# Modulated block with bidirectional SSD scan, spatial gating unit and convolutional FFN

A Trainium2 kernel in Tile, and a series of changes to it. Each change is traced through the code, then its result is given.

The kernel processes 1152 tokens as nine chunks of 128 and runs its token projections as three matmuls per 128-row weight block, with weights and activations split into high and low F32R parts. `decays` turns the softplus step sizes into running sums `acst`, a per-token bias `nb` equal to `lndt - acst`, and state weights `wst`, and it sends the running sums to `acs_scr` in DRAM. For each head pair, `ssd_loads` broadcasts those sums into tile `R`, `mstage` adds `nb`, clamps the exponent at 60, applies `Exp` and multiplies by the masked `CB`, and `main` takes the resulting weights. Semaphores follow from the tracked reads and writes of each tile, while `tc.high_priority` and the order of the closures shape the schedule.

## The inputs

The reference program's inputs, by name, type and shape:

~~~text
x_prompt: float32 [1, 128, 1024]
x_sample: float32 [1, 1024, 1024]
state_ssd_fwd: float32 [1, 1, 32, 64, 128]
state_ssd_bwd: float32 [1, 1, 32, 64, 128]
c: float32 [1, 1024]
c_ctx: float32 [1024]
w_mod: float32 [1, 1024, 6144]
b_mod: float32 [1, 6144]
norm_mix_pre: float32 [1, 1024]
norm_mix_post: float32 [1, 1024]
norm_ffn_pre: float32 [1, 1024]
norm_ffn_post: float32 [1, 1024]
w_in: float32 [1, 1024, 9280]
ssd_conv_w: float32 [1, 3, 3072]
ssd_conv_b: float32 [1, 3072]
ssd_a_log: float32 [1, 2, 32]
ssd_dt_bias: float32 [1, 2, 32]
ssd_d: float32 [1, 32]
ssd_norm: float32 [1, 2048]
sgu_norm_w: float32 [1, 1024]
sgu_norm_b: float32 [1, 1024]
sgu_w: float32 [1, 8, 128, 128]
sgu_b: float32 [1, 8, 128]
w_branch_ssd: float32 [1, 2048, 1024]
w_branch_sgu: float32 [1, 1024, 1024]
w_out: float32 [1, 1024, 1024]
ffn_w_up: float32 [1, 1024, 5632]
ffn_conv_w: float32 [1, 3, 3, 5632]
ffn_conv_b: float32 [1, 5632]
ffn_w_down: float32 [1, 2816, 1024]
~~~

## The kernel

This version passes the check below. Parts that the changes do not touch are left out, as marked.

~~~python
import concourse.bass as bass
import concourse.tile as tile
from concourse import mybir
F32 = mybir.dt.float32
F32R = mybir.dt.float32r
AF = mybir.ActivationFunctionType
ALU = mybir.AluOpType
AX = mybir.AxisListType
PSUM = bass.MemoryType.PSUM
DRAM = bass.MemoryType.DRAM
EPS = 1e-6
T = 1152
NL = 1024
NC = 9
NTB = 3
TB = 384
GW = T + 1
NFF = 22
P_G1, P_G2, P_BM, P_C = 0, 8, 16, 64
P_CW, P_CB, P_D, P_SN = 80, 152, 176, 192
P_DT, P_AL, P_LW, P_LB = 208, 209, 210, 218
P_PM, P_PF = 226, 234
NPAR = 242
P_FW, P_FB = 0, 396
MT_DT, MT_U, MT_B, MT_C, MT_X, MT_Z, MT_GA, MT_GB = 0, 1, 9, 13, 17, 33, 49, 57
NGATE = [1, 1, 1, 0, 1, 1, 1, 0, 1, 1, 1, 0, 1, 1, 1, 0, 0]
NACT = 4
NXM, NWM, GBUF = 4, 10, 7
LAG0 = 12
LASTK = 4
P_SCAN, P_HT, P_MOD, P_DECAY = 50, 100, 200, 200
def gcol(t):
    return t if t < NL else t + 1
def segs(t0, t1):
    out = []
    if t0 < NL:
        out.append((t0, min(t1, NL), 0))
    if t1 > NL:
        out.append((max(t0, NL), t1, 1))
    return out
class Weights:
    def __init__(self, nc, pool, plan, ahead_load=3):
        self.nc, self.pool, self.plan = nc, pool, plan
        self.raw, self.parts, self.room = {}, {}, {}
        self.nl = self.ns = self.nu = 0
        self.al = ahead_load
    def _load(self):
        src = self.plan[self.nl]
        w = self.pool.tile([128, 512], F32, tag="wr", name=f"wr{self.nl}", bufs=3)
        self.nc.sync.dma_start(w if len(src.shape) == 2 else w.rearrange("p (k m) -> p k m", m=src.shape[2]), src)
        self.raw[self.nl] = w
        self.nl += 1
    def _split(self):
        i = self.ns
        w = self.raw.pop(i)
        if i in self.room:
            hi, lo = self.room[i]()
        else:
            hi = self.pool.tile([128, 512], F32R, tag="wh", name=f"wh{i}", bufs=4)
            lo = self.pool.tile([128, 512], F32R, tag="wl", name=f"wl{i}", bufs=4)
        self.nc.scalar.copy(hi, w)
        self.nc.vector.tensor_tensor(lo, w, hi.bitcast(F32), op=ALU.subtract)
        self.parts[i] = (hi, lo)
        self.ns += 1
    def advance(self, n):
        for _ in range(n):
            if self.ns < len(self.plan):
                while self.nl <= self.ns:
                    self._load()
                self._split()
            while self.nl < min(self.ns + self.al, len(self.plan)):
                self._load()
    def take(self, n):
        out = []
        for _ in range(n):
            while self.ns <= self.nu:
                self.advance(1)
            out.append(self.parts.pop(self.nu))
            self.nu += 1
        return out
def body(tc, A, O):
    nc = tc.nc
    V, S, PE, SP, GP = nc.vector, nc.scalar, nc.tensor, nc.sync, nc.gpsimd
    RT = "right"
    def pool(name, bufs=1, **kw):
        if kw.get("space") != DRAM:
            kw["reuse_waits"] = "tile"
        cm = tc.tile_pool(name=name, bufs=bufs, **kw)
        return cm, cm.__enter__()
    def close(*cms):
        for cm in cms:
            cm.__exit__(None, None, None)
# ... lines 93 to 96 left out
    acs_scr = dr.tile([16, 2, 2, NC, 128], F32, name="acs_scr")
    ysgu_scr = dr.tile([8, 128, T], F32, name="ysgu_scr")
    yssd_scr = dr.tile([16, 128, GW], F32, name="yssd_scr")
    ga_scr = dr.tile([8, 128, T], F32, name="ga_scr")
    gb_scr = dr.tile([8, 128, T], F32, name="gb_scr")
    x1_scr = dr.tile([NC, 128, 1024], F32, name="x1_scr")
    g_scr = dr.tile([NFF, 128, T], F32, name="g_scr")
    gate_scr = dr.tile([4, 1024], F32, name="gate_scr")
    par = cp.tile([128, NPAR], F32, name="par")
    SP.dma_start(par, A["par"])
    cst = cp.tile([128, 4, 128], F32, name="cst")
    SP.dma_start(cst, A["cst"])
    ident, Lo, Up, ones = (cst[:, i, :] for i in range(4))
    mhalf = cp.tile([128, 1], F32, name="mhalf")
    GP.memset(mhalf, -0.5)
    epst = cp.tile([128, 1], F32, name="epst")
    GP.memset(epst, EPS)
    ssq = cp.tile([128, T], F32, name="ssq")
    modc = cp.tile([128, 48, 2], F32, name="modc")
# ... lines 116 to 131 left out
    def both(mts):
        return [A["w_in"][mt, :, 4 * i:4 * i + 4] for mt in mts for i in range(2)]
# ... lines 134 to 162 left out
    W = Weights(nc, wp, plan)
    def mod_load(tile_, b, chs=(0, 1)):
        hs = {}
        for ch in chs:
            for r in range(2):
                hs[ch, r] = tile_(f"wmod{b}{ch}{r}").rearrange("p (k m) -> p k m", k=4)
                SP.dma_start(hs[ch, r], A["w_mod"][b, ch, r])
        return hs
    class cond:
        pass
    def cond_cols(pool_):
        cond.cs = pool_.tile([128, 8, 32], F32, name="cs")
        V.memset(cond.cs, 0.0)
        S.activation(cond.cs[:, :, 0:2], par[:, P_C:P_C + 16].rearrange("p (k s) -> p k s", s=2), AF.Silu)
    def mod_block(tile_, ps, b, hs):
        chs = sorted({ch for ch, _ in hs})
        for i, ch in enumerate(chs):
            for r in range(2):
                for j in range(4):
                    PE.matmul(ps[32 * j:32 * j + 32, 256 * i:256 * i + 256], lhsT=cond.cs[:, 4 * r + j, :], rhs=hs[ch, r][:, j, :],
                              start=r == 0, stop=r == 1, tile_position=(0, 32 * j))
        n = 256 * len(chs)
        row = tile_(f"modrow{b}{chs[0]}")[:, :n]
        S.copy(row, ps[:, :n])
        return row, 4 * b + 2 * chs[0], n // 128
    def mod_cols(tile_, ps, pt, b, hs, goff=None):
        row, c0, n = mod_block(tile_, ps, b, hs)
        for i in range(n):
            PE.transpose(pt[:, 128 * i:128 * i + 128], row[:, 128 * i:128 * i + 128], ident)
        m = modc[:, c0:c0 + n, :]
        V.tensor_reduce(m, pt[:, :128 * n].rearrange("p (i j s) -> p i s j", i=n, j=4)[:, :, 0:2, :], axis=AX.X, op=ALU.add)
        V.tensor_tensor(m, m, par[:, P_BM + c0:P_BM + c0 + n].unsqueeze(2).to_broadcast([128, n, 2]), op=ALU.add)
        if goff is not None:
            o = goff + c0 % 8
            V.scalar_tensor_tensor(m, m, 1.0, par[:, o:o + n].unsqueeze(2).to_broadcast([128, n, 2]), op0=ALU.add, op1=ALU.mult)
    def mod_dot(wt, junk, cc, m):
        for s in range(2):
            V.scalar_tensor_tensor(junk if s == 0 else wt, wt, 1.0, cc[:, s, :], op0=ALU.mult, op1=ALU.mult,
                                   accum_out=modc[:, m, s:s + 1])
    def mod_finish(c0, w=None, one=0.0):
        m = modc[:, c0:c0 + 8, :]
        V.tensor_tensor(m, m, par[:, P_BM + c0:P_BM + c0 + 8].unsqueeze(2).to_broadcast([128, 8, 2]), op=ALU.add)
        if w is not None:
            V.scalar_tensor_tensor(m, m, one, par[:, w:w + 8].unsqueeze(2).to_broadcast([128, 8, 2]), op0=ALU.add, op1=ALU.mult)
    def mod_rows(ps, room, gi, c0):
        PE.transpose(ps[:16, :128], modc[:, c0:c0 + 8, :].rearrange("p k s -> p (k s)"), ident)
        row = room[:16, :128]
        S.copy(row, ps[:16, :128])
        for s in range(2):
            SP.dma_start(gate_scr[2 * gi + s:2 * gi + s + 1, :].rearrange("o (k m) -> (o k) m", m=128), row[s:16:2, :])
    hh = hp.tile([128, 8, T], F32R, tag="hh", name="hh")
    hl = hp.tile([128, 8, T], F32R, tag="hl", name="hl")
    def rstd(x, n):
        V.tensor_scalar(x, x, 1.0 / n, EPS, op0=ALU.mult, op1=ALU.add)
        GP.tensor_tensor(x, x, mhalf.to_broadcast([128, x.shape[1]]), op=ALU.pow)
    def queue_behind(later, earlier):
        tc.add_manual_dep(later.ins, earlier.ins.name,
                          mybir.DependencyInfo(mybir.DependencyClass.NoSync, mybir.DependencyReason.DATA), reason="order")
    def build_hT(f, ps, hh, hl, t0, xs, ks, seg_shift, seg_scale):
# ... lines 222 to 224 left out
        for j, k in enumerate(ks):
            for i, x in enumerate(xs):
                PE.transpose(pv[:, j, 128 * i:128 * i + 128], x[:, 128 * k:128 * k + 128], ident)
        for j, k in enumerate(ks):
            for a, b, s in segs(t0, t0 + n):
                S.activation(fv[:, j, a - t0:b - t0], pv[:, j, a - t0:b - t0], AF.Identity,
                             scale=modc[:, 8 * seg_scale + k, s:s + 1], bias=modc[:, 8 * seg_shift + k, s:s + 1])
        hi, lo = (h[:, ks[0]:ks[0] + nk, t0:t0 + n] for h in (hh, hl))
        V.tensor_copy(hi, fv)
        V.tensor_tensor(lo, fv, hi.bitcast(F32), op=ALU.subtract)
    def gemm_cm(ps, parts, kh, kl, cols, first=True, last=True):
        n = len(parts) * 4
        for k in range(n):
            wh, wl = (p.rearrange("p (k m) -> p k m", m=128)[:, k % 4, :] for p in parts[k // 4])
            xh, xl = kh[:, k, cols], kl[:, k, cols]
            PE.matmul(ps, lhsT=wh, rhs=xh, start=first and k == 0, stop=False)
            PE.matmul(ps, lhsT=wh, rhs=xl, start=False, stop=False)
            PE.matmul(ps, lhsT=wl, rhs=xh, start=False, stop=last and k == n - 1)
# ... lines 243 to 247 left out
    def tbank(name):
        return pt_.tile([128, 512], F32, tag="t", name=name)
    def gbank(name):
        return pg.tile([128, 512], F32, tag="g", name=name)
    sr_cm, spr = pool("ssdR", side=RT)
    pad = spr.tile([128, T + 3], F32, name="pad")
    V.memset(pad, 0.0)
    V.memset(ssq, 0.0)
    TD = 640
    xd = spr.tile([128, T], F32, tag="z", name="xd")[:, :TD]
# ... lines 258 to 260 left out
    rs = ap.tile([128, NC], F32, name="rs0")
    xt = [ap.tile([128, 1024], F32, tag="x", name=f"x{c}", bufs=9) for c in range(NC)]
    def mtile(name):
        if name.startswith("wmod"):
            return ap.tile([128, 1024], F32, tag="wmod", name=name, bufs=NWM)
        return ap.tile([128, 1024], F32, tag="modrow", name=name, bufs=1)
    def x_load(tb):
        for c in range(3 * tb, 3 * tb + 3):
            SP.dma_start(xt[c], A["x"][128 * c:128 * c + 128, :])
    def x_norm(tb):
        r = slice(3 * tb, 3 * tb + 3)
        for c in range(3 * tb, 3 * tb + 3):
            jk = ap.tile([128, 1024], F32, tag="xj", name=f"xj{c}", bufs=2)
            S.activation(jk, xt[c], AF.Square, accum_out=rs[:, c:c + 1])
        rstd(rs[:, r], 1024)
        for c in range(3 * tb, 3 * tb + 3):
            V.tensor_scalar(xt[c], xt[c], rs[:, c:c + 1], None, op0=ALU.mult)
    def hT0(tb, ks):
        for k in ks:
            f = ap.tile([128, TB], F32, tag="hf", name=f"hf{tb}{k}", bufs=2)
            build_hT(f, tbank(f"pht{tb}{k}"), hh, hl, TB * tb, xt[3 * tb:3 * tb + 3], [k], 0, 1)
    def pad_in(tb, ps):
        for t0, t1, s in segs(TB * tb, TB * tb + TB):
            S.copy(pad[:, gcol(t0) + 1:gcol(t0) + 1 + t1 - t0], ps[:, t0 - TB * tb:t1 - TB * tb])
    def quarter(tb, ps, part, kq):
        for k in (2 * kq, 2 * kq + 1):
            wh, wl = (p.rearrange("p (k m) -> p k m", m=128)[:, k % 4, :] for p in part)
            xh, xl = hh[:, k, TB * tb:TB * tb + TB], hl[:, k, TB * tb:TB * tb + TB]
            PE.matmul(ps, lhsT=wh, rhs=xh, start=k == 0, stop=False)
            PE.matmul(ps, lhsT=wh, rhs=xl, start=False, stop=False)
            PE.matmul(ps, lhsT=wl, rhs=xh, start=False, stop=k == 7)
    def mod_load0(kq):
        return {b: mod_load(mtile, b, (kq % 2,)) for b in (kq // 2, 2 + kq // 2)}
    def mod_cols0(kq, hs):
        for b in (kq // 2, 2 + kq // 2):
            bank = tbank(f"pm{b}{kq}")
            with tc.high_priority(offset=P_MOD):
                mod_cols(mtile, bank[:, :256], bank[:, 256:], b, hs[b], P_G1 if b >= 2 else None)
    mw = [None] * 4
# ... lines 300 to 307 left out
    pu = [[gbank(f"pu0{tb}")[:, :TB] for tb in range(NTB)],
          [p.tile([128, 512], F32, tag=t, name=f"pu1{t}")[:, :TB] for p, t in ((pyo, "yo"), (pyd, "yd"), (pst, "st"))]]
    parts = {}
    def start(kq, tbs):
        for tb in tbs:
            if kq == 0:
                x_norm(tb)
            with tc.high_priority(offset=P_HT):
                hT0(tb, (2 * kq, 2 * kq + 1))
            for i in range(2):
                quarter(tb, pu[i][tb], parts[kq // 2][i], kq)
            if kq == 3:
                for j in range(2):
                    lo, hi = max(TB * tb, TD * j), min(TB * tb + TB, (TD, T)[j])
                    if lo < hi:
                        r = slice(64 * j, 64 * j + 64)
                        S.activation(xd[r, lo - TD * j:hi - TD * j], pu[0][tb][r, lo - TB * tb:hi - TB * tb],
                                     AF.Identity, bias=par[r, P_DT:P_DT + 1])
                pad_in(tb, pu[1][tb])
    mod_cols0(0, mw[0])
# ... lines 328 to 341 left out
    def inproj(sink):
        parts = W.take(2)
        for tb in range(NTB):
            ps = gbank("gps")[:, :TB]
            gemm_cm(ps, parts, hh, hl, slice(TB * tb, TB * tb + TB))
            W.advance(1 if tb else 0)
            sink(tb, ps)
            yield
    pending = []
    def run_unit(u, step=None):
        gen, tails = u
        for _ in gen:
            if pending:
                pending.pop(0)()
            if step:
                step()
        while pending:
            pending.pop(0)()
        pending.extend(tails)
    k_cm, kp = pool("tok")
    nb = kp.tile([128, NC, 64], F32, name="nb")
    wst = kp.tile([128, NC, 64], F32, name="wst")
    cdk = kp.tile([128, 8, 2, 32], F32, name="cdk")
    sb_cm, spb = pool("ssdB")
    u_cm, up = pool("dt")
    lndt = up.tile([128, NC, 64], F32, name="lndt")
    def softplus():
        e = up.tile([128, TD], F32, tag="dte", name="dte")
        s2 = up.tile([128, TD], F32, name="dts2")
        pl = up.tile([128, TD], F32, name="dtp")
        S.activation(e, xd, AF.Abs)
        S.activation(e, e, AF.Exp, scale=-1.0)
        V.tensor_scalar(pl, e, 2.0, None, op0=ALU.add)
        V.reciprocal(pl, pl)
        V.tensor_tensor(e, e, pl, op=ALU.mult)
        S.activation(s2, e, AF.Square)
        V.tensor_scalar(pl, s2, 1.0 / 17, None, op0=ALU.mult)
        for n in range(7, 0, -1):
            V.scalar_tensor_tensor(pl, pl, 1.0 / (2 * n + 1), s2, op0=ALU.add, op1=ALU.mult)
        V.scalar_tensor_tensor(pl, pl, 1.0, e, op0=ALU.add, op1=ALU.mult)
        V.tensor_scalar(xd, xd, 0.0, None, op0=ALU.max)
        V.scalar_tensor_tensor(xd, pl, 2.0, xd, op0=ALU.mult, op1=ALU.add)
        acol = up.tile([128, 1], F32, name="acol")
        S.activation(acol, par[:, P_AL:P_AL + 1], AF.Exp)
        V.tensor_scalar(acol, acol, -1.0, None, op0=ALU.mult)
        V.tensor_scalar(xa, xd, acol, None, op0=ALU.mult)
    xa = up.tile([128, TD], F32, name="xa")
    dtt = up.tile([128, NC, 64], F32, name="dtt")
    adt = up.tile([128, NC, 64], F32, name="adt")
    acst = up.tile([128, NC, 64], F32, name="acst")
    tot = up.tile([128, NC, 64], F32, name="tot")
    def decays():
        for src, dst in ((xd, dtt), (xa, adt)):
            ps = tbank("pdt")
            for i in range(4):
                PE.transpose(ps[:, 128 * i:128 * i + 128], src[:, 128 * i:128 * i + 128], ident)
            pv = ps.rearrange("p (c m) -> p c m", m=128)
            S.copy(dst[:, 0:4, :], pv[:, :, 0:64])
            V.tensor_copy(dst[:, 5:9, :], pv[:, :, 64:128])
        ps = tbank("pdt4")
        for j, src in enumerate((xd, xa)):
            PE.transpose(ps[:, 128 * j:128 * j + 128], src[:, 512:640], ident)
        for j, dst in enumerate((dtt, adt)):
            V.tensor_copy(dst[:, 4, :], ps[:, 128 * j:128 * j + 64])
        for d in range(2):
            a_d = adt[:, :, 32 * d:32 * d + 32]
            for lhs, dst in (((Lo, Up)[d], acst), (ones, tot)):
                pv = tbank(f"pacs{d}")[:, :288].rearrange("p (c h) -> p c h", h=32)
                PE.matmul(pv, lhsT=lhs, rhs=a_d, start=True, stop=True)
                V.tensor_copy(dst[:, :, 32 * d:32 * d + 32], pv)
        rows = up.tile([64, NC, 128], F32, name="rows")
        for b in range(3):
            ps = tbank(f"prow{b}")
            for i in range(3):
                PE.transpose(ps[:64, 128 * i:128 * i + 128], acst[:, 3 * b + i, :], ident)
            V.tensor_copy(rows[:, 3 * b:3 * b + 3, :], ps[:64, :384].rearrange("p (c m) -> p c m", m=128))
        for d in range(2):
            for h in range(2):
                SP.dma_start(acs_scr[:, d, h], rows[32 * d + h:32 * d + 32:2, :, :])
        V.tensor_scalar(lndt, dtt, 1e-18, None, op0=ALU.max)
        S.activation(lndt, lndt, AF.Ln)
        V.tensor_tensor(nb, lndt, acst, op=ALU.subtract)
        V.tensor_tensor(wst, tot, acst, op=ALU.subtract)
        S.activation(wst, wst, AF.Exp)
        V.tensor_tensor(wst, wst, dtt, op=ALU.mult)
        S.activation(cdk[:, :, 0, :], tot[:, 0:8, 0:32], AF.Exp)
        for k in range(8):
            S.activation(cdk[:, k, 1, :], tot[:, 7 - k, 32:64], AF.Exp)
    groups, xq = {}, {}
    def silu(x, room=None):
        t = pad[:, 1:1 + x.shape[1]] if room is None else room
        S.activation(t, x, AF.Tanh)
        V.scalar_tensor_tensor(x, t, 1.0, x, op0=ALU.add, op1=ALU.mult)
        if room is None:
            GP.memset(pad[:, NL + 1:NL + 2], 0.0)
    V.tensor_scalar(par[:, P_CW:P_CB + 24], par[:, P_CW:P_CB + 24], 0.5, None, op0=ALU.mult)
    def conv_gen(dst, cch, inp=True):
        if inp:
            yield from inproj(pad_in)
        w = [par[:, P_CW + 24 * i + cch:P_CW + 24 * i + cch + 1] for i in range(3)]
        S.activation(dst, pad[:, 1:1 + GW], AF.Identity, scale=w[1], bias=par[:, P_CB + cch:P_CB + cch + 1])
        V.scalar_tensor_tensor(dst, pad[:, 0:GW], w[0], dst, op0=ALU.mult, op1=ALU.add)
        V.scalar_tensor_tensor(dst, pad[:, 2:2 + GW], w[2], dst, op0=ALU.mult, op1=ALU.add)
        silu(dst, None if inp else up.tile([128, GW], F32, name="tanh0"))
    def to_tok(src, dst, nm, b):
        ps = tbank(f"pt{nm}{b}")
        for i in range(3):
            o = gcol(384 * b + 128 * i)
            PE.transpose(ps[:, 128 * i:128 * i + 128], src[:, o:o + 128], ident)
        S.copy(dst[:, 3 * b:3 * b + 3, :], ps[:, :384].rearrange("p (c m) -> p c m", m=128))
    class spa:
        pass
    def b_unit(g, inp=True):
        BT = spb.tile([128, GW], F32, tag="BT", name=f"BT{g}")
        Bt = spb.tile([128, NC, 128], F32, tag="Btok", name=f"Btok{g}")
        groups[g] = [BT, Bt]
        return conv_gen(BT, 16 + g, inp), [lambda b=b: to_tok(BT, Bt, f"B{g}", b) for b in range(3)]
    def c_unit(g):
        CT = spb.tile([128, GW], F32, tag="CT", name=f"CT{g}", bufs=2)
        def cb(b):
            if b == 0:
                groups[g] += [CT, spa.p.tile([128, 2, NC, 128], F32, tag="CB", name=f"CB{g}")]
            BT, _, _, CB = groups[g]
            pv = tbank(f"pcb{g}{b}")[:, :384].rearrange("p (c i) -> p c i", i=128)
            for i in range(3):
                o = gcol(384 * b + 128 * i)
                PE.matmul(pv[:, i, :], lhsT=BT[:, o:o + 128], rhs=CT[:, o:o + 128], start=True, stop=True)
            for d in range(2):
                V.tensor_tensor(CB[:, d, 3 * b:3 * b + 3, :], pv, (Lo, Up)[d].unsqueeze(1).to_broadcast([128, 3, 128]), op=ALU.mult)
        return conv_gen(CT, 20 + g), [lambda b=b: cb(b) for b in range(3)]
    def x_unit(q):
        X = spb.tile([128, GW], F32, tag="X", name=f"X{q}", bufs=3)
        def tok(b):
            if b == 0:
                xq[q] = (X, spa.p.tile([128, NC, 128], F32, tag="Xtok", name=f"Xtok{q}", bufs=2))
            to_tok(X, xq[q][1], f"X{q}", b)
        return conv_gen(X, q), [lambda b=b: tok(b) for b in range(3)]
    def z_unit(q):
        X = xq[q][0]
        def gen():
            zt = spr.tile([128, T], F32, tag="z", name=f"z{q}")
            def sink(tb, ps):
                S.activation(zt[:, TB * tb:TB * tb + TB], ps, AF.Copy, scale=0.5)
            yield from inproj(sink)
            silu(zt)
            for t0, t1, s in segs(0, T):
                xs = X[:, gcol(t0):gcol(t0) + t1 - t0]
                V.tensor_tensor(xs, xs, zt[:, t0:t1], op=ALU.mult)
                S.activation(zt[:, t0:t1], xs, AF.Square)
            V.tensor_tensor(ssq, ssq, zt, op=ALU.add)
            S.activation(X, X, AF.Copy, scale=par[:, P_SN + q:P_SN + q + 1])
            SP.dma_start(yssd_scr[q], X)
        return gen(), []
    class gtp:
        pass
    def gate_unit(dst):
        def sink(tb, ps):
            o = gtp.p.tile([128, TB], F32, tag="gt", name="gt", bufs=gtp.bufs)
            S.copy(o, ps)
            SP.dma_start(dst[:, TB * tb:TB * tb + TB], o)
        return inproj(sink), []
# ... lines 503 to 514 left out
    def cc_of(s):
        return [2 * s, 2 * s + 1] if s < 4 else [8]
    Rt, EPt, Ht = {}, {}, {}
    def ssd_loads(q, s):
        cc = cc_of(s)
        n = len(cc)
        R = spa.p.tile([128, 2, 2, 2, 128], F32, tag="R", name=f"R{q}{s}", bufs=3)
        if n == 2:
            SP.dma_start(R.rearrange("p d h c i -> p (d h) (c i)"),
                         acs_scr[q, :, :, cc[0]:cc[0] + 2].rearrange("d h c i -> (d h) (c i)").unsqueeze(0).to_broadcast([128, 4, 256]))
        else:
            SP.dma_start(R[:, :, :, 0, :].rearrange("p d h i -> p (d h) i"),
                         acs_scr[q, :, :, cc[0]].rearrange("d h i -> (d h) i").unsqueeze(0).to_broadcast([128, 4, 128]))
        Rt[q, s] = R
        if s < 4:
            E = spa.p.tile([128, 2, 2, 128], F32, tag="EP", name=f"EP{q}{s}", bufs=2)
            for h in range(2):
                SP.dma_start(E[64 * h:64 * h + 64].rearrange("p d c i -> p d (c i)"),
                             acs_scr[q, :, h, cc[0]:cc[0] + 2].rearrange("d c i -> d (c i)").unsqueeze(0).to_broadcast([64, 2, 256]))
            EPt[q, s] = E
        if s == 4:
            H = spa.p.tile([128, 8, 2, 128], F32, tag="H", name=f"H{q}", bufs=2)
            SP.dma_start(H[:, 0], A["h0"][q])
            Ht[q] = H
    def ssd(q):
        g = q // 4
        _, Bt, CT, CB = groups[g]
        X, Xt = xq[q]
        Dc = par[:, P_D + q:P_D + q + 1]
        def mstage(s):
            cc = cc_of(s)
            n = len(cc)
            R = Rt[q, s]
            for d in range(2):
                for h in range(2):
                    col = 32 * d + 2 * q + h
                    for i, c in enumerate(cc):
                        r = R[:, d, h, i, :]
                        if 4 * d + 2 * h + i < NACT:
                            S.activation(r, r, AF.Identity, bias=nb[:, c, col:col + 1])
                        else:
                            V.tensor_scalar(r, r, nb[:, c, col:col + 1], 60.0, op0=ALU.add, op1=ALU.min)
            Rv = R.rearrange("p d h c i -> p (d h) c i")[:, :, :n]
            if NACT:
                V.tensor_scalar(Rv[:, :NACT // 2], Rv[:, :NACT // 2], 60.0, None, op0=ALU.min)
            S.activation(Rv, Rv, AF.Exp)
            if s < 4:
                S.activation(EPt[q, s], EPt[q, s], AF.Exp)
            for d in range(2):
                if n == 2:
                    r = R[:, d].rearrange("p h c i -> p h (c i)")
                    cb = CB[:, d, cc[0]:cc[0] + 2, :].rearrange("p c i -> p (c i)").unsqueeze(1).to_broadcast([128, 2, 256])
                else:
                    r = R[:, d, :, 0, :]
                    cb = CB[:, d, cc[0], :].unsqueeze(1).to_broadcast([128, 2, 128])
                V.tensor_tensor(r, r, cb, op=ALU.mult)
            V.tensor_tensor(R[:, 0, :, :n], R[:, 0, :, :n], R[:, 1, :, :n], op=ALU.add)
        def xw(c0, n, d, dst):
            wv = wst[:, c0:c0 + n, 32 * d + 2 * q:32 * d + 2 * q + 2].unsqueeze(3).to_broadcast([128, n, 2, 64])
            V.tensor_tensor(dst.rearrange("p c (h e) -> p c h e", h=2), Xt[:, c0:c0 + n].rearrange("p c (h e) -> p c h e", h=2),
                            wv, op=ALU.mult)
        def chain(s):
            H = Ht[q]
            ks = [2 * s, 2 * s + 1] if s < 3 else [6]
            n = len(ks)
            x0 = spa.p.tile([128, 2, 128], F32, tag="xwf", name=f"xwf{q}{s}", bufs=2)[:, :n]
            x1 = spa.p.tile([128, 2, 128], F32, tag="xwb", name=f"xwb{q}{s}", bufs=2)[:, :n]
            xw(ks[0], n, 0, x0)
            cb0 = 7 - ks[-1]
            xw(cb0, n, 1, x1)
            ps = pst.tile([128, 2, 2, 128], F32, tag="st", name=f"pst{q}{s}")
# ... lines 586 to 588 left out
            for i, k in enumerate(ks):
                cd = cdk[:, k, :, 2 * q:2 * q + 2].unsqueeze(3).to_broadcast([128, 2, 2, 64])
                V.tensor_tensor(H[:, k + 1].rearrange("p d (h e) -> p d h e", h=2), H[:, k].rearrange("p d (h e) -> p d h e", h=2),
                                cd, op=ALU.mult)
                V.tensor_tensor(H[:, k + 1], H[:, k + 1], ps[:, i], op=ALU.add)
        def ctx_state():
            x0 = spa.p.tile([128, 2, 128], F32, tag="xwf", name=f"xwc{q}", bufs=2)
            for d in range(2):
                xw(8, 1, d, x0[:, d:d + 1])
            ps = pst.tile([128, 2, 2, 128], F32, tag="st", name=f"pstc{q}")
            so = spa.p.tile([128, 2, 128], F32, tag="so", name=f"so{q}")
            for d in range(2):
                PE.matmul(ps[:, 0, d, :], lhsT=x0[:, d, :], rhs=Bt[:, 8, :], start=True, stop=True)
            S.copy(so, ps[:, 0])
            for d in range(2):
                SP.dma_start(O[2 + d][0, 0, 2 * q:2 * q + 2].rearrange("h p n -> (h p) n"), so[:, d, :])
        def main(s):
            cc = cc_of(s)
            n = len(cc)
            R = Rt.pop((q, s))
            o = gcol(128 * cc[0])
            if s < 4:
                H = Ht[q]
                yo = pyo.tile([128, 2, 2, 128], F32, tag="yo", name=f"yo{q}{s}")
# ... lines 613 to 616 left out
            yd = pyd.tile([128, 512], F32, tag="yd", name=f"yd{q}{s}")[:, :128 * n]
# ... lines 618 to 622 left out
            if s < 4:
                E = EPt.pop((q, s))
                V.tensor_tensor(E, E, yo, op=ALU.mult)
                V.scalar_tensor_tensor(xv, xv, Dc, E[:, 0].rearrange("p c i -> p (c i)"), op0=ALU.mult, op1=ALU.add)
                V.tensor_tensor(xv, xv, E[:, 1].rearrange("p c i -> p (c i)"), op=ALU.add)
                V.tensor_tensor(xv, xv, yd, op=ALU.add)
            else:
                V.scalar_tensor_tensor(xv, xv, Dc, yd, op0=ALU.mult, op1=ALU.add)
        def nxt(s):
            if q + 1 < 16:
                ssd_loads(q + 1, s)
        def step(*fs):
            def run():
                for f, *a in fs:
                    f(*a)
            return run
# ... lines 639 to 642 left out
    def merge(fills, steps):
        nf = 3 * len(fills)
        st = {"k": 0, "d": 0}
        def adv():
            with tc.high_priority(offset=P_SCAN):
                steps[st["d"]]()
            st["d"] += 1
        def step():
            st["k"] += 1
            while st["d"] < len(steps) * st["k"] // nf:
                adv()
# ... lines 654 to 657 left out
    def flush():
        while pending:
            pending.pop(0)()
    run_unit(b_unit(0, False))
    with tc.high_priority(offset=P_DECAY):
        softplus()
    def decays_first():
        with tc.high_priority(offset=P_DECAY):
            decays()
    pending.insert(0, decays_first)
# ... lines 668 to 688 left out
                def nxt_steps(i, q=q, lazy=lazy):
                    if not lazy:
                        flush()
                        lazy.extend(ssd(q + 1))
                    return lazy[0][i]()
# ... lines 694 to 701 left out
    yu_cm, yup = pool("yu")
    u_cm, up = pool("sgu")
    vtok = up.tile([128, NC, 1024], F32, name="vtok")
    wsT = up.tile([128, 8, 128], F32, name="wsT")
    sb = up.tile([128, 8, 128], F32, name="sb")
    stat = up.tile([128, NC, 2, 6], F32, name="stat")
    def bias(hb):
        ps = tbank(f"prs{hb}")
        PE.matmul(ps, lhsT=ones, rhs=wsT[:, 4 * hb:4 * hb + 4, :], start=True, stop=True)
        for g in range(4 * hb, 4 * hb + 4):
            V.scalar_tensor_tensor(sb[:, g, :], ps[:, 128 * (g % 4):128 * (g % 4) + 128], par[:, P_LB + g:P_LB + g + 1], sb[:, g, :],
                                   op0=ALU.mult, op1=ALU.add)
    vw = [yup.tile([128, 8, TB], F32R, tag=f"yu{n}", name=f"vw{n}").rearrange("p k t -> p (k t)") for n in "hl"]
    for i in v_at:
# ... lines 716 to 729 left out
    mv = up.tile([128, NC, 2], F32, name="mv")
    rv = up.tile([128, NC], F32, name="rv")
    def layernorm(tb):
        r = slice(3 * tb, 3 * tb + 3)
        for c in range(3 * tb, 3 * tb + 3):
            V.bn_aggr(mv[:, c, :], stat[:, c])
        V.tensor_copy(rv[:, r], mv[:, r, 1])
        rstd(rv[:, r], 1)
        for c in range(3 * tb, 3 * tb + 3):
            V.tensor_scalar(vtok[:, c], vtok[:, c], mv[:, c, 0:1], rv[:, c:c + 1], op0=ALU.subtract, op1=ALU.mult)
    def u_unit(g):
        def sink(tb, ps):
            pt = tbank(f"psg{g}{tb}")
            for i in range(3):
                PE.matmul(pt[:, 128 * i:128 * i + 128], lhsT=vtok[:, 3 * tb + i, 128 * g:128 * g + 128], rhs=wsT[:, g, :],
                          start=True, stop=True)
            o = up.tile([128, TB], F32, tag="vt", name=f"sg{g}{tb}", bufs=3)
            V.scalar_tensor_tensor(o.rearrange("p (c i) -> p c i", i=128), pt[:, :TB].rearrange("p (c i) -> p c i", i=128),
                                   par[:, P_LW + g:P_LW + g + 1], sb[:, g, :].unsqueeze(1).to_broadcast([128, 3, 128]),
                                   op0=ALU.mult, op1=ALU.add)
            V.tensor_tensor(o, o, ps, op=ALU.mult)
            if tb == 0:
                S.copy(yu[0][:, g], o)
                V.tensor_tensor(yu[1][:, g], o, yu[0][:, g].bitcast(F32), op=ALU.subtract)
            else:
                SP.dma_start(ysgu_scr[g, :, TB * tb:TB * tb + TB], o)
        return inproj(sink), []
    def xm(name):
        return rp.tile([128, 1024], F32, tag="xm", name=name, bufs=NXM)
    cc = up.tile([128, 2, 1024], F32, name="cc")
    junk = rp.tile([128, 1024], F32, tag="gate", name="mjunk")
    mods = []
    def mod_load1():
        m = len(mods)
        if m < 32:
            wt = xm(f"wmt{m}")
            SP.dma_start(wt, A["w_modt"][m])
            mods.append(wt)
    def mod_step():
        m = mod_step.n
        if m < 32:
# ... lines 771 to 773 left out
            if m % 8 == 7:
                i = m // 8
                mod_finish(16 + m - 7, (P_PM, None, P_G2, P_PF)[i], 1.0 if i == 2 else 0.0)
                if i in (0, 3):
                    mod_rows(pst.tile([128, 512], F32, tag="st", name=f"pmr{i}"),
                             up.tile([128, 128], F32, tag="mrow", name=f"mrow{i}"), i // 3, 16 + m - 7)
    mod_step.n = 0
    def loads(c):
        if c == 0:
            SP.dma_start(cc.rearrange("p s k -> p (s k)"), A["cond"].to_broadcast([128, 2048]))
        elif c == 1:
            SP.dma_start(wsT, A["sgu_w"])
            SP.dma_start(sb, A["sgu_b"].to_broadcast([128, 1024]).rearrange("p (g i) -> p g i", g=8))
        elif c < 4:
            mod_load1()
            mod_load1()
    for h in range(2):
# ... lines 791 to 793 left out
        for c in range(NC):
# ... lines 795 to 801 left out
            if h == 0 and c in (6, 7):
                bias(c - 6)
            if h and c % 3 == 2:
                layernorm(c // 3)
        W.advance(2)
    yu = [yup.tile([128, 8, TB], F32R, tag=f"yu{n}", name=f"yu{n}_0") for n in "hl"]
# ... lines 808 to 816 left out
    for tb in range(NTB):
        r = rb[:, TB * tb:TB * tb + TB]
        ps = tbank(f"pssq{tb}")
        PE.matmul(ps[:, :TB], lhsT=ones, rhs=r, start=True, stop=True)
        S.activation(r, ps[:, :TB], AF.Sqrt, scale=1.0 / 2048, bias=epst)
        V.reciprocal(r, r)
    close(st_cm, yd_cm, yo_cm, t_cm, g_cm)
    h2h = hp.tile([128, 8, T], F32R, tag="hh", name="h2h")
    h2l = hp.tile([128, 8, T], F32R, tag="hl", name="h2l")
# ... lines 826 to 828 left out
    def gbank2(name):
        return pg.tile([128, 512], F32, tag="g", name=name)
    def gate_tile(i):
        t = rp.tile([128, 1024], F32, tag="gate", name=f"gate{i}")
        SP.dma_start(t, gate_scr[i:i + 1, :].to_broadcast([128, 1024]))
        return t
    def y_load(kind, tb, k):
        r = xm(f"yr{kind}{tb}{k}")[:, :2 * TB].rearrange("p (i t) -> p i t", i=2)
        for i in range(2):
            if kind == "u":
                SP.dma_start(r[:, i, :], ysgu_scr[k + i, :, TB * tb:TB * tb + TB])
            else:
                for a, b, s in segs(TB * tb, TB * tb + TB):
                    SP.dma_start(r[:, i, a - TB * tb:b - TB * tb], yssd_scr[k + i, :, gcol(a):gcol(a) + b - a])
        return r
    def y_split(r, dst, k):
        for i in range(2):
            S.copy(dst[0][:, k + i], r[:, i])
            V.tensor_tensor(dst[1][:, k + i], r[:, i], dst[0][:, k + i].bitcast(F32), op=ALU.subtract)
    def token_rms(c, m, src, gate, x_src, name):
        a2 = rp.tile([128, 2], F32, tag="a2", name=f"{name}a2{c}", bufs=4)
# ... lines 850 to 854 left out
        r = rp.tile([128, 1], F32, tag="a1", name=f"{name}a1{c}", bufs=4)
        V.tensor_tensor(r, a2[:, 0:1], a2[:, 1:2], op=ALU.add)
        rstd(r, 1024)
        for i in range(2):
            h = slice(512 * i, 512 * i + 512)
            V.scalar_tensor_tensor(jk[:, h], src[i], r, gate[:, h], op0=ALU.mult, op1=ALU.mult)
            V.tensor_tensor(xr[:, h], xr[:, h], jk[:, h], op=ALU.add)
        return xr, jk
    gate = gate_tile(0)
    ys = [bp.tile([128, 16, TB], F32R, tag=f"ys{n}", name=f"ys{n}_0") for n in "hl"]
    for k in range(0, 16, 2):
        y_split(y_load("s", 0, k), ys, k)
    for tb in range(NTB):
# ... lines 868 to 870 left out
        def out_k(k):
            if k == 0:
                outs.extend([po.tile([128, 512], F32, tag=f"o{c}{h}", name=f"o{tb}{c}{h}") for h in range(2)] for c in range(3))
# ... lines 874 to 886 left out
        for mt in range(8):
            gt = []
            for nm, scr in (("a", ga_scr), ("b", gb_scr)):
                t = rp.tile([128, TB], F32, tag="gt", name=f"g{nm}{tb}{mt}", bufs=3)
# ... lines 891 to 911 left out
            if mt < 7:
                mh, ml = (bp.tile([128, TB], F32R, tag=f"m{n}", name=f"m{n}{tb}{mt}", bufs=2) for n in "hl")
            else:
                mh, ml = (rp.tile([128, TB], F32R, tag="hf", name=f"m{n}{tb}{mt}", bufs=2) for n in "hl")
# ... lines 916 to 924 left out
        if tb < 2:
            ys = [bp.tile([128, 16, TB], F32R, tag=f"ys{n}", name=f"ys{n}_{tb + 1}") for n in "hl"]
            yu = [yup.tile([128, 8, TB], F32R, tag=f"yu{n}", name=f"yu{n}_{tb + 1}") for n in "hl"]
# ... lines 928 to 930 left out
        def rms(c, o, m=None):
            g = gate if c < 8 else gate_tile(1)
            x1, m = token_rms(c, m, o, g, A["x"][128 * c:128 * c + 128, :], "m")
            SP.dma_start(x1_scr[c], x1)
            a1 = rp.tile([128, 1], F32, tag="a1", name=f"n{c}", bufs=4)
            S.activation(m, x1, AF.Square, accum_out=a1)
            rstd(a1, 1024)
            V.tensor_scalar(m, x1, a1, None, op0=ALU.mult)
            return m
        def hT(c, ms, ks, tag):
            f = rp.tile([128, TB], F32, tag="hf", name=f"hf{c}{ks[0]}", bufs=2)
            ps = po.tile([128, 512], F32, tag=f"o{tag // 2}{tag % 2}", name=f"pht{c}{ks[0]}")
            build_hT(f, ps, h2h, h2l, 128 * c, ms, ks, 3, 4)
        def behind(tb=tb, outs=outs):
            ms = [rms(c, outs[c - 3 * tb]) for c in range(3 * tb, 3 * tb + 3)]
            return [lambda k=k: hT(3 * tb, ms, [k], k % 6) for k in range(8)]
    close(b_cm, yu_cm)
    f_cm, fp = pool("ffn")
    fpar = fp.tile([128, 440], F32, name="fpar")
    SP.dma_start(fpar, A["fpar"])
    U = [[fp.tile([128, 18, 66], F32, name=f"U{i}{j}") for j in range(2)] for i in range(2)]
# ... lines 952 to 956 left out
    def up_gemm(kk, half, parts, tb):
        u = U[half][kk % 2]
        ps = gbank2(f"pup{kk}{half}{tb}")[:, :TB]
        gemm_cm(ps, parts, h2h, h2l, slice(TB * tb, TB * tb + TB))
        for a, b, s in segs(TB * tb, TB * tb + TB):
            src = ps[:, a - TB * tb:b - TB * tb]
            if s == 0:
                S.copy(u[:, a // 64:b // 64, 1:65], src.rearrange("p (r c) -> p r c", c=64))
            else:
                S.copy(u[:, 16, 1:66], src[:, 0:65])
                S.copy(u[:, 17, 0:65], src[:, 63:128])
    def ffn_conv(kk, half):
        fc = kk + NFF * half
        u = U[half][kk % 2]
        acc = fp.tile([128, T], F32, tag=f"acc{half}", name=f"acc{fc}", bufs=2)
# ... lines 972 to 985 left out
    def down_mm(outs, k, parts, g, c):
        mh, ml = g
        cs_ = slice(128 * c, 128 * c + 128)
        for h in range(2):
            wh, wl = parts[h]
            PE.matmul(outs[c][h], lhsT=mh[:, cs_], rhs=wh, start=k == 0, stop=False)
            PE.matmul(outs[c][h], lhsT=ml[:, cs_], rhs=wh, start=False, stop=False)
            PE.matmul(outs[c][h], lhsT=mh[:, cs_], rhs=wl, start=False, stop=k == NFF - 1)
    def split_g(src, k, nm, bufs):
        mh = fp.tile([128, TB], F32R, tag="gh", name=f"gh{nm}{k}", bufs=bufs)
        ml = fp.tile([128, TB], F32R, tag="gl", name=f"gl{nm}{k}", bufs=bufs)
        S.copy(mh, src)
        V.tensor_tensor(ml, src, mh.bitcast(F32), op=ALU.subtract)
        return mh, ml
    def pair_end(kk):
        b = ffn_conv(kk, 1) if kk == 0 else None
        a = ffn_conv(kk, 0)
        b = b or ffn_conv(kk, 1)
        S.activation(a, a, AF.Gelu_apprx_tanh)
        V.tensor_tensor(a, a, b, op=ALU.mult)
        SP.dma_start(g_scr[kk, :, TB:T], a[:, TB:T])
        gl[kk] = split_g(a[:, :TB], kk, "0_", GBUF)
    def out_banks(tb):
        return [[po.tile([128, 512], F32, tag=f"o{c}{h}", name=f"fo{tb}{c}{h}") for h in range(2)] for c in range(3)]
    for kk in range(NFF):
        if kk == 0:
            ms = [rms(c, outs[c - 6], fp.tile([128, T], F32, tag=f"acc{c % 2}", name=f"m{c}", bufs=2)[:, :1024]) for c in range(6, 9)]
# ... lines 1013 to 1023 left out
            gates = [gate_tile(2), fp.tile([128, 1024], F32, name="gate3")]
# ... lines 1025 to 1046 left out
    def final(outs, tb, evac):
        srcs = []
        for c in range(3):
            src, m = outs[c], None
            if evac:
# ... lines 1052 to 1055 left out
                m = fp.tile([128, 1024], F32, tag="jk", name=f"jk{tb}{c}")
# ... lines 1057 to 1066 left out
    def g_load(tb, kk):
        r = fp.tile([128, TB], F32, tag="gr", name=f"gr{tb}{kk}", bufs=3)
        SP.dma_start(r, g_scr[kk, :, TB * tb:TB * tb + TB])
        return split_g(r, kk, f"{tb}_", GBUF)
    def room(i, j):
        t = fp.tile([128, T], F32R, tag=f"acc{j % 2}", name=f"wacc{i}", bufs=2)
        return t[:, :512], t[:, 512:1024]
# ... lines 1074 to 1100 left out
    def tiles(w, nk):
        return np.ascontiguousarray(w.reshape(nk, 128, -1, 128).transpose(2, 1, 0, 3))
    def cols(v):
        return v.reshape(-1, 128).T
# ... lines 1105 to 1140 left out
_OUTS = [(1, 128, 1024), (1, 1024, 1024), (1, 1, 32, 64, 128), (1, 1, 32, 64, 128)]
def kernel(**inputs):
# ... lines 1143 to 1148 left out
    for n, v in lay.items():
        arrays[f"in_{n}"] = v
        args[n] = nc.dram_tensor(f"in_{n}", v.shape, F32, kind="ExternalInput").ap()
    outs = [nc.dram_tensor(f"out_{i}", s, F32, kind="ExternalOutput").ap() for i, s in enumerate(_OUTS)]
# ... lines 1153 to 1157 left out
~~~

## The check

Each version is built for the chip and then run in the instruction-level simulator with its race detector on. The run must end, and the outputs must be finite and agree with the reference within bounds. A version can fail by a data race (a PSUM bank conflict among them), a semaphore race, a deadlock, NaN or inf, wrong values, a read of memory that it has not written, or a refusal by the build. The simulator fills memory that was never written with NaN and refuses most reads of bytes that still belong to an earlier tile. Tile gives a tile its slot at its first write; tiles of one tag take their slots in the order in which the code first writes them, while other ready work may be reordered; a deadlock over slots is found when the kernel is built.

## Change 1, to the kernel above

~~~diff
--- before.py
+++ after.py
@@ -361,6 +361,7 @@
     k_cm, kp = pool("tok")
     nb = kp.tile([128, NC, 64], F32, name="nb")
     wst = kp.tile([128, NC, 64], F32, name="wst")
+    top = kp.tile([128, 1], F32, name="top")
     cdk = kp.tile([128, 8, 2, 32], F32, name="cdk")
     sb_cm, spb = pool("ssdB")
     u_cm, up = pool("dt")
@@ -420,7 +421,14 @@
                 SP.dma_start(acs_scr[:, d, h], rows[32 * d + h:32 * d + 32:2, :, :])
         V.tensor_scalar(lndt, dtt, 1e-18, None, op0=ALU.max)
         S.activation(lndt, lndt, AF.Ln)
-        V.tensor_tensor(nb, lndt, acst, op=ALU.subtract)
+        V.tensor_reduce(top, lndt.rearrange("p c m -> p (c m)"), axis=AX.X, op=ALU.max)
+        tops = up.tile([128, 128], F32, name="tops")
+        V.tensor_copy(tops, top.to_broadcast([128, 128]))
+        ps = tbank("ptop")
+        PE.transpose(ps[:, :128], tops, ident)
+        V.tensor_reduce(top, ps[:, :128], axis=AX.X, op=ALU.max)
+        V.tensor_tensor(nb, acst, lndt, op=ALU.subtract)
+        V.tensor_scalar(nb, nb, top, None, op0=ALU.add)
         V.tensor_tensor(wst, tot, acst, op=ALU.subtract)
         S.activation(wst, wst, AF.Exp)
         V.tensor_tensor(wst, wst, dtt, op=ALU.mult)
~~~

The change adds a tile `top`, fills it in `decays` with the maximum of `lndt` over all partitions, and stores `acst - lndt + top` in `nb`. Two things are to be checked: whether `top` holds the same maximum on every partition after the transpose through `ptop`, and whether the `nb` that `mstage` adds to `R` has the sign and offset that its exponent needs.

The first `tensor_reduce` leaves on each partition the maximum of its 9 × 64 = 576 `lndt` values. `tops` repeats that value over 128 columns, so after `PE.transpose` every row of `ps` holds all 128 partition maxima. The second `tensor_reduce` therefore puts the same global maximum on every partition, and its write of `top` is tracked behind the copy that read it. This place holds.

`R` is loaded from `acs_scr`, the transposed `acst`: it holds acs_i along the free axis, and `nb` belongs to partition j. The weight needs exp(acs_i - acs_j + lndt_j). `nb` is now acs_j - lndt_j + top, and `mstage` still adds it to `R` unnegated.

On the diagonal the weight should be dt_j and becomes exp(2·acs_j)·max(dt)/dt_j, which falls as dt_j grows. The clamp at 60 keeps everything finite, so masked products are still 0. `wst` does not read `nb`, so the states sent to `O[2 + d]` stay right, while `main` takes wrong weights from `R` and the token outputs are wrong.

Verdict: it gives wrong values.

Result: the version gave wrong values.

~~~text
output 0 (1, 128, 1024): relative error 6.705e-01 (under 2e-2 is asked for); farthest at (0, 19, 415): 16.678878784179688 for -26.621692657470703
output 1 (1, 1024, 1024): relative error 6.785e-01 (under 2e-2 is asked for); farthest at (0, 419, 942): -18.78075408935547 for 13.480938911437988
output 2 (1, 1, 32, 64, 128): relative error 6.466e-06 (under 2e-2 is asked for); farthest at (0, 0, 22, 9, 69): 2.124995231628418 for 2.1250298023223877
output 3 (1, 1, 32, 64, 128): relative error 4.607e-06 (under 2e-2 is asked for); farthest at (0, 0, 19, 3, 34): 5.169675350189209 for 5.169715404510498
~~~

## Change 2, to the kernel above

This one passes the check and is taken as given; a later change starts from it.

~~~diff
--- before.py
+++ after.py
@@ -361,6 +361,7 @@
     k_cm, kp = pool("tok")
     nb = kp.tile([128, NC, 64], F32, name="nb")
     wst = kp.tile([128, NC, 64], F32, name="wst")
+    top = kp.tile([128, 1], F32, name="top")
     cdk = kp.tile([128, 8, 2, 32], F32, name="cdk")
     sb_cm, spb = pool("ssdB")
     u_cm, up = pool("dt")
~~~

## Change 3, on top of change 2

~~~diff
--- before.py
+++ after.py
@@ -24,7 +24,6 @@
 P_FW, P_FB = 0, 396
 MT_DT, MT_U, MT_B, MT_C, MT_X, MT_Z, MT_GA, MT_GB = 0, 1, 9, 13, 17, 33, 49, 57
 NGATE = [1, 1, 1, 0, 1, 1, 1, 0, 1, 1, 1, 0, 1, 1, 1, 0, 0]
-NACT = 4
 NXM, NWM, GBUF = 4, 10, 7
 LAG0 = 12
 LASTK = 4
@@ -421,7 +420,14 @@
                 SP.dma_start(acs_scr[:, d, h], rows[32 * d + h:32 * d + 32:2, :, :])
         V.tensor_scalar(lndt, dtt, 1e-18, None, op0=ALU.max)
         S.activation(lndt, lndt, AF.Ln)
-        V.tensor_tensor(nb, lndt, acst, op=ALU.subtract)
+        V.tensor_reduce(top, lndt.rearrange("p c m -> p (c m)"), axis=AX.X, op=ALU.max)
+        tops = up.tile([128, 128], F32, name="tops")
+        V.tensor_copy(tops, top.to_broadcast([128, 128]))
+        ps = tbank("ptop")
+        PE.transpose(ps[:, :128], tops, ident)
+        V.tensor_reduce(top, ps[:, :128], axis=AX.X, op=ALU.max)
+        V.tensor_tensor(nb, acst, lndt, op=ALU.subtract)
+        V.tensor_scalar(nb, nb, top, None, op0=ALU.add)
         V.tensor_tensor(wst, tot, acst, op=ALU.subtract)
         S.activation(wst, wst, AF.Exp)
         V.tensor_tensor(wst, wst, dtt, op=ALU.mult)
@@ -551,14 +557,9 @@
                     col = 32 * d + 2 * q + h
                     for i, c in enumerate(cc):
                         r = R[:, d, h, i, :]
-                        if 4 * d + 2 * h + i < NACT:
-                            S.activation(r, r, AF.Identity, bias=nb[:, c, col:col + 1])
-                        else:
-                            V.tensor_scalar(r, r, nb[:, c, col:col + 1], 60.0, op0=ALU.add, op1=ALU.min)
+                        S.activation(r, r, AF.Relu, scale=-1.0, bias=nb[:, c, col:col + 1])
             Rv = R.rearrange("p d h c i -> p (d h) c i")[:, :, :n]
-            if NACT:
-                V.tensor_scalar(Rv[:, :NACT // 2], Rv[:, :NACT // 2], 60.0, None, op0=ALU.min)
-            S.activation(Rv, Rv, AF.Exp)
+            S.activation(Rv, Rv, AF.Exp, scale=-1.0, bias=top)
             if s < 4:
                 S.activation(EPt[q, s], EPt[q, s], AF.Exp)
             for d in range(2):
~~~

The change computes the maximum of `lndt` into `top`, redefines `nb` around it, and replaces the clamp at 60 in `mstage` with a `Relu` and a negated `Exp` biased by `top`. Two things are to be checked: whether `Relu` then `Exp` leaves every unmasked exponent at `R + lndt - acst`, and whether `top` holds the maximum over all partitions before `nb` and `mstage` read it.

With x = R + lndt - acst, the stored `nb` makes the `Relu` argument -R + acst - lndt + top = top - x. The `Exp` then sees -max(top - x, 0) + top = min(x, top). `Lo` or `Up` both builds the running sums in `acst` and masks `CB`, so an unmasked pair has i at or after j in that direction. `adt` is a softplus value times the negative `acol`, hence acs_i - acs_j is at most 0 and x is at most lndt_j, which is at most `top`. Every unmasked exponent is kept. A masked one is held at or below `top`, so its `Exp` is at most the largest step size, finite, and the zero of `CB` removes it.

`tops` spreads each partition's maximum of 576 values over 128 columns, the transpose puts all 128 maxima on every row, and the second `tensor_reduce` writes the global maximum everywhere. That write precedes the `tensor_scalar` that completes `nb`, so a `mstage` that follows `nb` follows `top` too. `top` lies in pool `tok` beside `nb`. Both places hold.

Verdict: it passes the check.

Result: the version passed the check.

## Change 4, on top of change 3

~~~diff
--- before.py
+++ after.py
@@ -557,9 +557,7 @@
                     col = 32 * d + 2 * q + h
                     for i, c in enumerate(cc):
                         r = R[:, d, h, i, :]
-                        S.activation(r, r, AF.Relu, scale=-1.0, bias=nb[:, c, col:col + 1])
-            Rv = R.rearrange("p d h c i -> p (d h) c i")[:, :, :n]
-            S.activation(Rv, Rv, AF.Exp, scale=-1.0, bias=top)
+                        S.activation(r, r, AF.Exp, bias=nb[:, c, col:col + 1])
             if s < 4:
                 S.activation(EPt[q, s], EPt[q, s], AF.Exp)
             for d in range(2):
~~~

The change replaces the `Relu` and negated `Exp` in `mstage` with a single `Exp` per slice of `R`, with bias `nb` and scale one. Two things are to be checked: whether `nb` as `decays` stores it is the term that `R` needs added for the exponent, and whether every `Exp` result is finite when the multiply by `CB` meets a masked zero.

In the version it starts from, `decays` stores `nb` as acst - lndt + top, built to meet a negated `R` in `Relu` and a second negation in `Exp`. `R` holds acs_i, loaded from `acs_scr`, and the weight must be exp(acs_i - acs_j + lndt_j). The new line has scale one, so it computes exp(acs_i + acs_j - lndt_j + top). Both acs_j and lndt_j carry the wrong sign, and `top` is no longer cancelled. On the diagonal the weight should be dt_j and becomes exp(2·acs_j)·max(dt)/dt_j, so small steps are weighted up instead of down.

Running sums of the nonpositive `adt` are at most 0, so the exponent is at most top - lndt_j. The floor of 1e-18 makes lndt_j at least -41.45, and the sum stays below 88.72 for any step size under e^47. The products with masked zeros are 0, so nothing turns nonfinite.

`wst` does not read `nb`, so the states written to `O[2 + d]` are unaffected. `main` pops `R` with the wrong weights, and the token outputs carry finite wrong values.

Verdict: it gives wrong values.

Result: the version gave wrong values.

~~~text
output 0 (1, 128, 1024): relative error 6.705e-01 (under 2e-2 is asked for); farthest at (0, 19, 415): 16.678882598876953 for -26.621694564819336
output 1 (1, 1024, 1024): relative error 6.785e-01 (under 2e-2 is asked for); farthest at (0, 419, 942): -18.780752182006836 for 13.480951309204102
output 2 (1, 1, 32, 64, 128): relative error 5.238e-06 (under 2e-2 is asked for); farthest at (0, 0, 18, 50, 69): 2.7433950901031494 for 2.7434229850769043
output 3 (1, 1, 32, 64, 128): relative error 8.840e-06 (under 2e-2 is asked for); farthest at (0, 0, 8, 57, 113): 4.608850479125977 for 4.608713150024414
~~~
